# A change to a kernel

A Trainium2 kernel in raw Bass. Each change is traced through the code before it is run; then its result is given, and at the end why.

## The inputs

From the reference program:

~~~python
D_MODEL = 1024
BATCH = 1
SEQ = 256
DEPTH = 2
N_RET_HEADS = 4
RET_HEAD_DIM = 128
RET_WIDTH = N_RET_HEADS * RET_HEAD_DIM
POOL_WINDOWS = (2, 4, 8, 16)
POOL_GROUP_DIM = 128
POOL_WIDTH = len(POOL_WINDOWS) * POOL_GROUP_DIM
MIX_WIDTH = RET_WIDTH + POOL_WIDTH
IN_WIDTH = 4 * RET_WIDTH + POOL_WIDTH
CHUNK = 128
ROPE_BASE = 10000.0
CONV_WIDTH = 31
D_FF = -(-8 * D_MODEL // (3 * 256)) * 256
EPS = 1e-6
N_EVEN = (DEPTH + 1) // 2
N_ODD = DEPTH // 2
N_MIXERS = 2
CONV_WIDTH_2 = 3
HEAD_DIM = 64
N_Q_HEADS = D_MODEL // HEAD_DIM
N_KV_HEADS = 4
GROUP = N_Q_HEADS // N_KV_HEADS
WINDOW = 128
BLOCK = 128
D_FF_2 = ((8 * D_MODEL // 3 + 255) // 256) * 256
QKV_WIDTH = (N_Q_HEADS + 2 * N_KV_HEADS) * HEAD_DIM
N_CONV_LAYERS = (DEPTH + 1) // 2
N_ATTN_LAYERS = DEPTH // 2
_drawn_inputs = setup_inputs
def setup_inputs(seed=0):
    out = dict(first_inputs(seed))
    for name, value in second_inputs(seed + 1).items():
        if name != "x":
            out[name + "_2"] = value
    return out
def setup_inputs(seed=0):
    import zlib
    import numpy as np
    out = dict(_drawn_inputs(seed))
    spreads = {}
    factors = {'conv_b_pw1': 7.315,
     'conv_b_dw': 3.604,
     'conv_ln_b': 7.818,
     'conv_b_pw2': 4.713,
     'attn_q_gain_2': 5.508,
     'attn_k_gain_2': 7.588,
     'attn_sinks_2': 74.83}
    for name, (base, spread) in spreads.items():
        noise = np.random.default_rng([zlib.crc32(name.encode()), seed]).standard_normal(out[name].shape)
        drawn = base * np.exp(spread * noise) if base else spread * noise
        out[name] = __import__('jax').numpy.asarray(drawn.astype(out[name].dtype))
    for name, factor in factors.items():
        out[name] = (out[name] * factor).astype(out[name].dtype)
    return out
~~~

## The kernel

This version passes the check below. Parts that the changes do not touch are left out, as marked.

~~~python
from contextlib import ExitStack
import numpy as np
import concourse.bass as bass
from concourse import mybir
F32 = mybir.dt.float32
F32R = mybir.dt.float32r
I32 = mybir.dt.int32
ALU = mybir.AluOpType
ACT = mybir.ActivationFunctionType
AX = mybir.AxisListType
P = 128
D = 1024
T = 256
KD = D // P
# ... lines 15 to 25 left out
N_RET = 5
# ... lines 27 to 38 left out
C_ID, C_DEC, C_NEG, C_COR, C_MASK = 0, 128, 128 + 1024, 1536, 1600
# ... lines 40 to 49 left out
G_QK, G_V, G_U, G_G, G_MO = 0, 64, 96, 128, 160
# ... lines 51 to 66 left out
def upto(g):
    assert g in MARKS
    return int(MARKED[g])
def stretch(ap, axis, n):
    shape = list(ap.shape)
    shape.insert(axis, n)
    return ap.unsqueeze(axis).broadcast_to(shape)
def halves(ap):
    return ap.rearrange("p (a b) -> p a b", a=2)
# ... lines 76 to 89 left out
RET_ORDER = (4, 5, 6, 7, 0, 1, 2, 3)
LAST_LATE = (0, 1, 2, 3, 4, 5, 6, 8, 9, 10, 11, 12, 13, 14, 7, 15)
# ... lines 92 to 117 left out
    before = {key: order[n - 4] if n >= 4 else (("s", 2, 0), ("x", 0, 0), ("x", 1, 0), ("w", 1, 0))[n]
              for n, key in enumerate(order)}
# ... lines 120 to 130 left out
        self.sem, self.n = sem, 0
# ... lines 132 to 135 left out
def model_kernel(nc, w, poolw, xT, pos, cols, rows, consts, shifts, out):
    ctx = ExitStack()
    with ctx:
        def sb(name, shape, dt=F32):
            return ctx.enter_context(nc.sbuf_tensor(name, shape, dt))
        def sem(name):
            return ctx.enter_context(nc.semaphore(name))
# ... lines 143 to 146 left out
        x2 = sb("x2", [P, KD, 2, T], F32R)
        f2 = sb("f2", [P, KF, 2, T], F32R)
        xh, xl, fh, fl = x2[:, :, 0, :], x2[:, :, 1, :], f2[:, :, 0, :], f2[:, :, 1, :]
# ... lines 150 to 155 left out
        rbc = sb("rbc", [P, T])
# ... lines 157 to 160 left out
        st = sb("st", [P, 6, 2])
# ... lines 162 to 164 left out
        banks = ctx.enter_context(nc.psum_tensor("banks", [P, 8, 512], F32))
        ident = cst[:, C_ID:C_ID + P]
# ... lines 167 to 169 left out
        s_hi, s_lo, s_tiles = sem("hi"), sem("lo"), sem("tiles")
# ... lines 171 to 174 left out
        s_dg, s_spread, s_rbc = sem("dg"), sem("spread"), sem("rbc")
        s_fh, s_fl = sem("fh"), sem("fl")
        dv, pl = Own(sem("dve_own")), Own(sem("pool_own"))
        def colv(name, i):
            return col[:, COLS[name] + i:COLS[name] + i + 1]
        def scratch(off, n):
            return scr[:, off:off + n]
# ... lines 182 to 224 left out
        def early_hi(e, k):
            e.wait_ge(s_first[max(k // 2 + 1, min(k, 1)) if k else 0], 16)
            e.activation(early_half(hi_t, k), early_raw(k), ACT.Copy).then_inc(s_hi if k % 2 else s_hi_half, 1)
        def early_lo(e, k):
            e.wait_ge(s_hi if k % 2 else s_hi_half, k // 2 + 1)
            e.tensor_tensor(early_half(lo_t, k), early_raw(k), early_half(hi_t, k).bitcast(F32),
                            ALU.subtract).then_inc(s_lo if k % 2 else s_lo_half, 1)
        def split_hi(e, p):
            arrived(e, p)
            if p >= RING:
                e.wait_ge(s_tiles, upto(8 * (p - RING) + 7))
            e.activation(hi_t[:, p % RING, :], raw_of(p), ACT.Copy).then_inc(s_hi, 1)
        def split_lo(e, p):
            if p >= RING:
                e.wait_ge(s_tiles, upto(8 * (p - RING) + 7))
            e.wait_ge(s_hi, p + 1)
            e.tensor_tensor(lo_t[:, p % RING, :], raw_of(p), hi_t[:, p % RING, :].bitcast(F32),
                            ALU.subtract).then_inc(s_lo, 1)
# ... lines 243 to 251 left out
        def act_xh(e, i, k):
            if i:
                e.wait_ge(s_h, h_done(i, k))
            e.activation(xh[:, k, :], h[:, k, :], ACT.Copy, scale=gain(i, k)).then_inc(s_xh, 1)
        def dve_xl(e, i, k):
            e.wait_ge(s_xh, x_done(i, k))
            e.scalar_tensor_tensor(xl[:, k, :], h[:, k, :], gain(i, k), xh[:, k, :].bitcast(F32), ALU.mult,
                                   ALU.subtract).then_inc(s_xl, 1)
        def act_square(e, i, k):
            two = i == 4
            for n, (dst, by) in enumerate(((ssum, {}), (ssum2, {"scale": colv("fin_g", k)}))[:1 + two]):
# ... lines 263 to 286 left out
        def tile(e, g, dst, k, parts, first, last, arrives=None):
            slot, r = piece(e, g)
            c = slice(r * P, (r + 1) * P)
            if r == 0:
                e.wait_ge(s_hi, g // 8 + 1)
            if arrives:
                e.wait_ge(*arrives[0])
            e.matmul(dst, hi_t[:, slot, c], parts[:, k, 0, :], start=first, stop=False, skip_group_check=True)
            if arrives:
                e.wait_ge(*arrives[1])
            e.matmul(dst, hi_t[:, slot, c], parts[:, k, 1, :], start=False, stop=False, skip_group_check=True)
            if r == 0:
                e.wait_ge(s_lo, g // 8 + 1)
            m = e.matmul(dst, lo_t[:, slot, c], parts[:, k, 0, :], start=False, stop=last, skip_group_check=True)
            if g in MARKS:
                m.then_inc(s_tiles, 1)
        def broad_run(e, g, to, ks, parts, last_k, arrives=None, order=None, low_to=None, low_first=False):
            n = len(to)
            def high():
                for j in order or range(n):
# ... lines 307 to 312 left out
                    m = e.matmul(halves(banks[:, to[j], :]), hi_t[:, slot, r * P:(r + 1) * P], parts[:, ks[j], :, :],
                                 start=ks[j] == 0 and not low_first, stop=low_first and ks[j] == last_k, skip_group_check=True)
                    if low_first and g + j in MARKS:
                        m.then_inc(s_tiles, 1)
                if low_to is not None:
                    m.then_inc(s_high_sums, 1)
            def low():
                own = low_to is not None
                for j in range(n):
                    slot, r = piece(e, g + j)
                    if r == 0:
                        e.wait_ge(s_lo, (g + j) // 8 + 1)
                    m = e.matmul(banks[:, low_to if own else to[j], 0:T], lo_t[:, slot, r * P:(r + 1) * P], parts[:, ks[j], 0, :],
                                 start=(own or low_first) and ks[j] == 0, stop=not low_first and ks[j] == last_k,
                                 skip_group_check=True)
                    if not low_first and g + j in MARKS:
                        m.then_inc(s_tiles, 1)
            if low_first:
                low()
                high()
            else:
                high()
                low()
        def strip(e, g, dsts, k, first, last, arrives=None):
            slot, r = piece(e, g)
            c = slice(r * P, (r + 4) * P)
            for i in range(2):
                t = slice(i * P, (i + 1) * P)
                if r == 0 and i == 0:
                    e.wait_ge(s_hi, g // 8 + 1)
                if arrives and i == 0:
                    e.wait_ge(*arrives[0])
                e.matmul(dsts[i], xh[:, k, t], hi_t[:, slot, c], start=first, stop=False, skip_group_check=True)
                if arrives and i == 0:
                    e.wait_ge(*arrives[1])
                e.matmul(dsts[i], xl[:, k, t], hi_t[:, slot, c], start=False, stop=False, skip_group_check=True)
                if r == 0 and i == 0:
                    e.wait_ge(s_lo, g // 8 + 1)
                m = e.matmul(dsts[i], xh[:, k, t], lo_t[:, slot, c], start=False, stop=last, skip_group_check=True)
            if g + 3 in MARKS:
                m.then_inc(s_tiles, 1)
        def x_of(i, k):
            return (s_xh, x_done(i, k)), (s_xl, x_done(i, k))
        def f_of(s, n):
            return (s_fh, f_done(s, n)), (s_fl, f_done(s, n))
# ... lines 358 to 366 left out
        def dve_mean(e, i):
            e.wait_ge(s_col_sums, i + 1)
            m = e.tensor_scalar(st[:, 0, :], banks[:, rms_bank(i), 0:2], 1.0 / D, EPS, ALU.mult, ALU.add)
            if i == 4:
                m = e.tensor_scalar(st[:, 2, :], banks[:, rms_bank(i), 2:4], 1.0 / D, None, ALU.mult)
            m.then_inc(s_mean, 1)
        def pool_pow(e, i):
            e.wait_ge(s_mean, i + 1)
            e.tensor_tensor(st[:, 1, :], st[:, 0, :], mh[:, 0:2], ALU.pow).then_inc(s_pow, 1)
        def dve_dg(e, i):
            e.wait_ge(s_pow, i + 1)
            for n in range(4 if i == 4 else 2):
                src = st[:, 3 if i == 4 and n < 2 else 1, n % 2:n % 2 + 1]
                e.tensor_scalar(dg4[:, n, :], ident, src, None, ALU.mult).then_inc(s_dg, 1)
# ... lines 381 to 385 left out
        def dve_rbc(e, i):
            e.wait_ge(s_spread, RBC_AT[i] + 1)
            e.tensor_copy(rbc[:, :], banks[:, rms_bank(i), 0:T]).then_inc(s_rbc, 1)
# ... lines 389 to 391 left out
        t_ring = [scratch(n * 512, 512) for n in range(3)]
        s_ring = [scratch(1536 + n * T, T) for n in range(2)]
        m_ring = [scratch(2048 + n * T, T) for n in range(2)]
        b_ring = [scratch(2560 + n * 512, 512) for n in range(2)]
        def pair_of(u, half):
            return banks[:, PAIRS[u % 3]:PAIRS[u % 3] + 2, half * T:(half + 1) * T]
        def pe_ffn(e, f):
            i, g0, s = 2 * f + 1, G_FFN[f], 2 * f + 1
            both = [PAIRS[v] + t for v in range(WIDE) for t in range(2)]
            for first, n in ((0, 2), (2, 2), (4, 2), (6, 1), (7, 1)):
                broad_run(e, g0 + 4 * first, both * n, [k for k in range(first, first + n) for _ in both], x2, KD - 1,
                          lambda k: x_of(i, k))
            for u in range(WIDE, KF):
# ... lines 405 to 408 left out
                broad_run(e, g0 + 16 * u, [PAIRS[u % 3]] * KD + [PAIRS[u % 3] + 1] * KD, [*range(KD), *range(KD)], x2, KD - 1,
# ... lines 410 to 418 left out
        def dve_ffn(e, f):
# ... lines 420 to 423 left out
            def low(u):
                e.wait_ge(s_fh, f_done(s, u))
                e.tensor_tensor(fl[:, u, :], m_ring[u % 2], fh[:, u, :].bitcast(F32), ALU.subtract).then_inc(s_fl, 1)
            def add(u):
                e.wait_ge(s_side, KF * f + u + 1)
                e.tensor_tensor(halves(t_ring[u % 3]), pair_of(u, 0), halves(b_ring[u % 2]), ALU.add).then_inc(s_up, 1)
# ... lines 430 to 436 left out
            for u in range(KF):
# ... lines 438 to 441 left out
                both = halves(t_ring[u % 3])
                e.wait_ge(s_up, KF * f + u + 1)
                e.tensor_tensor(both, both, stretch(rbc[:, :], 1, 2), ALU.mult).then_inc(s_scaled, 1)
                if u == KF - 1:
# ... lines 446 to 448 left out
                    low(u - 1)
                    low(u)
# ... lines 451 to 453 left out
                if u:
                    gate(u - 1)
                    lo_to(e, c + (11 if u > 1 else 3))
                    low(u - 1)
            for n in range(KD):
# ... lines 459 to 462 left out
                else:
                    e.wait_ge(s_tiles, upto(c - 1))
# ... lines 465 to 468 left out
                if n == KD - 1:
# ... lines 470 to 472 left out
                    e.wait_ge(s_tiles, upto(c - 1))
# ... lines 474 to 482 left out
        def act_ffn(e, f):
            i, g0, s = 2 * f + 1, G_FFN[f], 2 * f + 1
            def high(u):
                e.wait_ge(s_gated, KF * f + u + 1)
                e.activation(fh[:, u, :], m_ring[u % 2], ACT.Copy).then_inc(s_fh, 1)
            def side(u):
                e.wait_ge(s_tiles, upto(g0 + 16 * max(u, 1) + 15))
                if u >= 2:
                    e.wait_ge(s_up, KF * f + u - 1)
                e.activation(halves(b_ring[u % 2]), pair_of(u, 1), ACT.Copy).then_inc(s_side, 1)
# ... lines 493 to 495 left out
            for u in range(KF):
# ... lines 497 to 505 left out
                e.activation(s_ring[u % 2], t_ring[u % 3][:, 0:T], ACT.Silu).then_inc(s_silu, 1)
# ... lines 507 to 528 left out
        def pe_out_blocks(e, s, g0, n_outer, order, first, last):
            for b in range(first, last):
                pe_out_block(e, s, g0, n_outer, order, b % 8, b // 8)
# ... lines 532 to 535 left out
        def dve_out(e, s, g0, n_outer, bias=None):
# ... lines 537 to 541 left out
            for pair in range(4):
                c = g0 + 8 * n_outer + (8 - n_outer) * (2 * pair + 2)
                lo_to(e, c)
                e.wait_ge(s_tiles, upto(c - 1))
                ps = banks[:, OUT_BANKS[pair], :]
                if bias is None:
                    both = h[:, 2 * pair:2 * pair + 2, :]
                    e.tensor_tensor(both, halves(ps), both, ALU.add).then_inc(s_h, 1)
                else:
                    for j in (2 * pair, 2 * pair + 1):
                        e.scalar_tensor_tensor(h[:, j, :], ps[:, (j % 2) * T:(j % 2 + 1) * T], colv(bias, j), h[:, j, :],
# ... lines 553 to 570 left out
        def act_start(e):
            e.dma_start(col[:, 0:FIRST_COLS], cols[:, 0:FIRST_COLS]).then_inc(s_col0, 16)
            e.wait_ge(s_one, 1)
            e.activation(st[:, 5, 0:1], one[:, 0:1], ACT.Copy)
# ... lines 575 to 585 left out
        def dve_start(e):
# ... lines 587 to 595 left out
            n = dv.mark(e.tensor_scalar(w1, w0, colv("inv", 0), None, ALU.mult))
# ... lines 597 to 599 left out
            n = dv.mark(e.tensor_scalar(kk, kk, MAGIC, None, ALU.subtract))
# ... lines 601 to 613 left out
            e.tensor_scalar(w0, w0, PI_IN, -PI_IN, ALU.min, ALU.max).then_inc(s_angle, 1)
        def pool_start(e):
            for k in range(KD):
                if k % 2 == 0:
                    e.wait_ge(s_x[k // 2], 16)
                if k == 0:
                    pl.mark(e.tensor_tensor(ssum[:, :], h[:, 0, :], h[:, 0, :], ALU.mult))
                    continue
                m = pl.mark(e.tensor_tensor(sq[:, k % 2, :], h[:, k, :], h[:, k, :], ALU.mult))
                e.wait_ge(pl.sem, m)
                if k > 1:
                    e.wait_ge(s_ssum, k - 1)
                e.tensor_tensor(ssum[:, :], ssum[:, :], sq[:, k % 2, :], ALU.add).then_inc(s_ssum, 1)
        UPW = 16 + T
# ... lines 628 to 634 stand in the diff
        tb = [scratch(R0 + 1024 + n * 512, 512) for n in range(2)]
        R1 = R0 + 2048
# ... lines 637 to 652 stand in the diff
            half, at = k % 2, k // 2 + 1
            dsts = [banks[:, v, t * T:(t + 1) * T] for v in range(2) for t in range(2)]
            cols_of = [slice((4 * half + j) * P, (4 * half + j + 1) * P) for j in range(4)]
            e.wait_ge(s_hi if half else s_hi_half, at)
            e.wait_ge(s_xh, x_done(0, k))
            for j in range(4):
                e.matmul(dsts[j], hi_t[:, k // 2, cols_of[j]], x2[:, k, 0, :], start=k == 0 and j % 2 == 0, stop=False,
                         skip_group_check=True)
            e.wait_ge(s_xl, x_done(0, k))
            for j in range(4):
                e.matmul(dsts[j], hi_t[:, k // 2, cols_of[j]], x2[:, k, 1, :], start=False, stop=False,
                         skip_group_check=True)
            e.wait_ge(s_lo if half else s_lo_half, at)
            for j in range(4):
                m = e.matmul(dsts[j], lo_t[:, k // 2, cols_of[j]], x2[:, k, 0, :], start=False, stop=k == KD - 1,
                             skip_group_check=True)
            if half:
                m.then_inc(s_tiles, 1)
        def pe_retention(e):
            for k in range(KD):
                pe_first_tiles(e, k)
            for u in range(2, 4):
                for t in range(2):
                    for k in range(KD):
                        c = 16 * u + 8 * t + k
                        if c == 48:
                            pe_col_sums(e, 0)
                        if c == 60:
                            pe_spread(e, 0)
                        tile(e, G_QK + c, banks[:, u, t * T:(t + 1) * T], k, x2, k == 0, k == KD - 1)
            for k in range(KD):
                strip(e, G_V + 4 * k, (banks[:, 4, :], banks[:, 5, :]), k, k == 0, k == KD - 1)
            for u in range(2):
                e.wait_ge(s_qk, u + 1)
# ... lines 687 to 702 stand in the diff
            m.then_inc(s_pv, 1)
            for hd in range(4):
                c = slice(hd * P, (hd + 1) * P)
# ... lines 706 to 720 stand in the diff
        def pe_pool(e, half):
            ps = banks[:, half, :]
            e.wait_ge(s_pw, 16)
            e.wait_ge(s_u, half + 1)
            e.wait_ge(s_y, 2 * half + 2)
            for a in range(2):
                gi = 2 * half + a
                m = plain(e, ps[:, a * T:(a + 1) * T], pw[:, gi, :], y_ap[gi])
            m.then_inc(s_pp, 1)
        def pe_head_scores(e, hd):
            ps = banks[:, 4 + hd, :]
            e.wait_ge(s_qk, 3 + hd // 2)
            if hd == 0:
                e.wait_ge(s_v, 2)
            plain(e, ps[:, 0:T], qk[:, 4 + hd, 0:P], qk[:, hd, :])
            plain(e, ps[:, T:T + P], qk[:, 4 + hd, P:T], qk[:, hd, P:T]).then_inc(s_scores, 1)
        def act_retention(e):
            hi_to(e, 35)
            e.wait_ge(s_angle, 2)
            e.activation(sin, w1, ACT.Sin, scale=colv("sgn", 0))
            e.activation(cos, w0, ACT.Sin).then_inc(s_sines, 1)
            for u, c in zip(range(4), (51, 59, 67, 75)):
                hi_to(e, c)
                ps = banks[:, u, :]
                e.wait_ge(s_tiles, upto(16 * max(u, 1) + 15))
                if u >= 2:
# ... lines 747 to 755 stand in the diff
                for a in range(2):
# ... lines 757 to 773 stand in the diff
            e.wait_ge(s_cst, 16)
            dve_dg(e, 0)
            lo_to(e, 60)
            dve_rbc(e, 0)
            e.wait_ge(s_sines, 1)
            e.tensor_tensor(cosr, cos, rbc[:, :], ALU.mult)
            tables = dv.mark(e.tensor_tensor(sinr, sin, rbc[:, :], ALU.mult))
            for u, c in zip(range(4), (63, 67, 71, 75)):
                lo_to(e, c)
                ps = banks[:, u, :]
                e.wait_ge(s_swap, u + 1)
                if u == 0:
                    e.wait_ge(dv.sem, tables)
                e.tensor_tensor(halves(ta[u % 2]), halves(ps), stretch(cosr, 1, 2), ALU.mult)
                n = dv.mark(e.tensor_tensor(halves(tb[u % 2]), halves(tb[u % 2]), stretch(sinr, 1, 2), ALU.mult))
                e.wait_ge(dv.sem, n)
                e.tensor_tensor(qk[:, 2 * u:2 * u + 2, :], halves(ta[u % 2]), halves(tb[u % 2]), ALU.add).then_inc(s_qk, 1)
            lo_to(e, 96)
            e.wait_ge(s_tiles, upto(G_V + 31))
            for a in range(2):
                m = vm[:, 4 * a:4 * a + 4]
                n = dv.mark(e.tensor_reduce(m, by_head(banks[:, 4 + a, :]), AX.X, ALU.add))
                e.wait_ge(dv.sem, n)
                n = dv.mark(e.tensor_scalar(m, m, st[:, 1, a:a + 1], 1.0 / P, ALU.mult, ALU.mult))
                e.wait_ge(dv.sem, n)
                e.scalar_tensor_tensor(by_head(vt[:, a, :]), by_head(banks[:, 4 + a, :]), st[:, 1, a:a + 1],
                                       stretch(m, 2, P), ALU.mult, ALU.subtract).then_inc(s_v, 1)
            for u in range(2):
                c = G_U + 16 * (u + 1)
                lo_to(e, c)
                e.wait_ge(s_tiles, upto(c - 1))
                e.tensor_tensor(up[:, 2 * u:2 * u + 2, 16:UPW], halves(banks[:, u, :]), stretch(rbc[:, :], 1, 2),
                                ALU.mult).then_inc(s_u, 1)
            e.wait_ge(s_qk, 4)
            for gi in range(4):
                e.wait_ge(s_win, gi + 1)
                e.scalar_tensor_tensor(y_ap[gi], wide[(0, 0, 1, 1)[gi]][:, 16:UPW], 1.0 / (2 << gi), up[:, gi, 16:UPW],
                                       ALU.mult, ALU.subtract).then_inc(s_y, 1)
            e.wait_ge(s_y, 4)
            def masked(hd):
                e.wait_ge(s_scores, hd + 1)
                ps = banks[:, 4 + hd, :]
                dec = cst[:, C_DEC + T * hd:C_DEC + T * hd + T]
                e.tensor_tensor(sT[:, hd, 0:T], ps[:, 0:T], dec, ALU.mult)
                e.tensor_tensor(sT[:, hd, T:T + P], ps[:, T:T + P], dec[:, 0:P], ALU.mult).then_inc(s_sT, 1)
            def pooled_low(half):
                e.wait_ge(s_fh, f_done(0, 2 * half + 1))
                for a in range(2):
# ... lines 822 to 841 stand in the diff
                e.wait_ge(s_osq, a + 1)
                n = dv.mark(e.tensor_reduce(gst[:, 4 * a:4 * a + 4], by_head(osq[a]), AX.X, ALU.add))
            e.wait_ge(dv.sem, n)
# ... lines 845 to 865 stand in the diff
            pool_pow(e, 0)
            read = {0: 0, 1: 0}
            at = 0
            e.wait_ge(s_cst, 16)
            for gi in range(4):
                e.wait_ge(s_u, gi // 2 + 1)
                cur = up[:, gi, :]
                for s in range(gi + 1):
                    sh = 1 << s
                    low = 2 * sh - 1
                    dst = wide[at % 2]
                    if read[at % 2]:
                        e.wait_ge(s_y, read[at % 2])
                    e.wait_ge(pl.sem, pl.n)
                    pl.mark(e.tensor_tensor(dst[:, low:UPW], cur[:, low:UPW], cur[:, low - sh:UPW - sh], ALU.add))
# ... lines 881 to 887 left out
            e.wait_ge(s_gmean, 1)
            e.tensor_tensor(gst[:, 8:16], gst[:, 0:8], mh[:, 0:8], ALU.pow).then_inc(s_gpow, 1)
        US_C, SW, NU = 288, 284, 3
        u_r = [scratch(n * US_C, US_C) for n in range(NU)]
        C0 = NU * US_C
        ct_r = [scratch(C0 + n * 512, 512) for n in range(2)]
        cs_r = [scratch(C0 + 1024 + n * T, T) for n in range(2)]
        C1 = C0 + 1024 + 2 * T
        dw = scratch(C1, 8 * T).rearrange("p (a b) -> p a b", a=8)
        C2 = C1 + 8 * T
        NQ = 4
        dsq = scratch(C2, NQ * T).rearrange("p (a b) -> p a b", a=NQ)
        sum_q = scratch(C2 + NQ * T, T)
        C3 = C2 + (NQ + 1) * T
        NS = 3
        stack = [scratch(C3 + n * 4 * SW, 4 * SW).rearrange("p (a b) -> p a b", a=4) for n in range(NS)]
        C4 = C3 + NS * 4 * SW
        diags = [scratch(C4 + n * PIECE, PIECE).rearrange("p (a b c) -> p a b c", a=4, b=8) for n in range(NS)]
# ... lines 906 to 917 left out
        def c_pair(u, half):
            return banks[:, CPAIRS[u % 3]:CPAIRS[u % 3] + 2, half * T:(half + 1) * T]
# ... lines 920 to 939 left out
        def pe_conformer(e):
            for u in range(KD):
# ... lines 942 to 947 left out
                broad_run(e, G_PW1 + 16 * u, [CPAIRS[u % 3]] * KD + [CPAIRS[u % 3] + 1] * KD, [*range(KD), *range(KD)], x2, KD - 1,
# ... lines 949 to 976 left out
            pe_out_blocks(e, 2, G_PW2, N_CONF, range(KD), 0, 8 * N_CONF)
# ... lines 978 to 995 left out
        def act_conformer(e):
# ... lines 997 to 1004 left out
            for u in range(KD):
                c = G_PW1 + 16 * (u + 1)
                hi_to(e, c)
                e.wait_ge(s_tiles, upto(c - 1))
                if u:
                    e.wait_ge(s_cup, u)
                e.activation(halves(cb), c_pair(u, 1), ACT.Copy).then_inc(s_cside, 1)
                if u < KD - 1:
                    hi_to(e, c + 3)
                for v in ((), (0, 1))[u == 1] if u < 2 else (u,):
# ... lines 1015 to 1017 left out
                    e.activation(cs_r[v % 2], ct_r[v % 2][:, T:2 * T], ACT.Sigmoid,
                                 bias=colv("b_pw1", 8 + v)).then_inc(s_sig, 1)
# ... lines 1020 to 1028 left out
            e.activation(cs_r[0][:, 0:1], cs_r[0][:, 0:1], ACT.Silu)
            e.wait_ge(s_cstat, 1)
            for j in range(KD):
# ... lines 1032 to 1034 left out
                if j >= NQ:
                    e.wait_ge(s_fl, f_done(2, j - NQ))
                e.activation(dsq[:, j % NQ, :], dw[:, j, :], ACT.Silu, scale=colv("ln_g", j),
                             bias=colv("ln_b", j)).then_inc(s_cz, 1)
                e.wait_ge(s_cz, j + 1)
                e.activation(fh[:, j, :], dsq[:, j % NQ, :], ACT.Copy).then_inc(s_fh, 1)
        def dve_conformer(e):
            def add(u):
# ... lines 1043 to 1045 left out
                e.tensor_tensor(halves(ct_r[u % 2]), c_pair(u, 0), halves(cb), ALU.add).then_inc(s_cup, 1)
            def scale(u):
                both = halves(ct_r[u % 2])
                e.wait_ge(s_cup, u + 1)
                if u < KD - 1:
                    e.tensor_tensor(both, both, stretch(rbc[:, :], 1, 2), ALU.mult).then_inc(s_cscaled, 1)
                    return
                e.tensor_tensor(both[:, 1, :], both[:, 1, :], rbc[:, :], ALU.mult).then_inc(s_cscaled, 1)
                n = dv.mark(e.tensor_tensor(both[:, 0, :], both[:, 0, :], rbc[:, :], ALU.mult))
                e.wait_ge(dv.sem, n)
            def glu(u):
# ... lines 1057 to 1061 left out
                e.scalar_tensor_tensor(u_r[u % NU][:, 30:30 + T], ct_r[u % 2][:, 0:T], colv("b_pw1", u), cs_r[u % 2],
                                       ALU.add, ALU.mult).then_inc(s_cu, 1)
            def diagonals(u):
# ... lines 1065 to 1067 left out
                e.tensor_tensor(diags[u % NS].rearrange("p a b c -> p (a b) c"), stretch(mask, 1, 32), stretch(by_tap, 2, 32),
                                ALU.mult).then_inc(s_diag, 1)
            def take(u):
                ps = banks[:, CONV_BANKS[u % 2], 0:T]
                e.wait_ge(s_conv, u + 1)
                if u < 2:
                    e.tensor_scalar(dw[:, u, :], ps, colv("b_dw", u), None, ALU.add).then_inc(s_dw, 1)
                else:
                    e.scalar_tensor_tensor(dw[:, u, :], ps, colv("b_dw", u), shift, ALU.add, ALU.subtract).then_inc(s_dw, 1)
# ... lines 1077 to 1091 left out
            scale(0)
            scale(1)
# ... lines 1094 to 1096 left out
            for u in range(2, KD):
# ... lines 1098 to 1100 left out
                scale(u)
# ... lines 1102 to 1111 left out
                if u == 5:
# ... lines 1113 to 1115 left out
                    e.tensor_tensor(dw[:, 0:2, :], dw[:, 0:2, :], stretch(shift, 1, 2), ALU.subtract).then_inc(s_cen, 1)
# ... lines 1117 to 1138 left out
            n = dv.mark(e.tensor_scalar(st[:, 2:4, :], ps[:, 0:4].rearrange("p (a b) -> p a b", a=2), 1.0 / D, None, ALU.mult))
            e.wait_ge(dv.sem, n)
            n = dv.mark(e.tensor_tensor(st[:, 4, :], st[:, 2, :], st[:, 2, :], ALU.mult))
            e.wait_ge(dv.sem, n)
            e.scalar_tensor_tensor(st[:, 0, :], st[:, 3, :], EPS, st[:, 4, :], ALU.add, ALU.subtract).then_inc(s_cmean, 1)
            for a in range(2):
                m = e.tensor_scalar(dg4[:, a, :], ident, st[:, 2, a:a + 1], None, ALU.mult)
            m.then_inc(s_cdg, 1)
            e.wait_ge(s_cpow, 1)
            for a in range(2):
                m = e.tensor_scalar(dg4[:, 2 + a, :], ident, st[:, 1, a:a + 1], None, ALU.mult)
            m.then_inc(s_cdg, 1)
            for j in range(KD):
# ... lines 1152 to 1154 left out
                n = dv.mark(e.tensor_tensor(dw[:, j, :], dw[:, j, :], banks[:, NORM_BANKS[0], 0:T], ALU.subtract))
# ... lines 1156 to 1158 left out
                if j:
                    low(e, j - 1)
            low(e, KD - 1)
        def low(e, j):
            e.wait_ge(s_fh, f_done(2, j))
            e.tensor_tensor(fl[:, j, :], dsq[:, j % NQ, :], fh[:, j, :].bitcast(F32), ALU.subtract).then_inc(s_fl, 1)
        def pool_conformer(e):
            e.wait_ge(s_fl, f_done(1, KF - 1))
# ... lines 1167 to 1169 left out
            e.tensor_tensor(st[:, 1, :], st[:, 0, :], mh[:, 0:2], ALU.pow).then_inc(s_cpow, 1)
        US = 8 + T
        su_r = [scratch(n * US, US) for n in range(2)]
        S0 = 2 * US
        sb_r = [scratch(S0 + n * T, T) for n in range(2)]
        sc_r = [scratch(S0 + 2 * T + n * T, T) for n in range(2)]
        sy_r = [scratch(S0 + 4 * T + n * T, T) for n in range(2)]
        r1b = scratch(SCR - T, T)
        s_spad, s_sc1, s_su, s_stap, s_sy, s_sgate, s_res = (
            sem("spad"), sem("sc1"), sem("su"), sem("stap"), sem("sy"), sem("sgate"), sem("res"))
        def pe_short(e):
            for u in range(16):
# ... lines 1182 to 1185 left out
                for t in range(2 - u % 2):
                    for k in range(KD):
                        half, of = divmod(LAST_LATE[8 * t + k], KD) if u == 0 else (t, k)
                        c = 24 * j + 16 * (u % 2) + 8 * half + of
# ... lines 1190 to 1193 left out
                        tile(e, G_CI + c, banks[:, SHORT_BANKS[u % n_banks], half * T:(half + 1) * T], of, x2,
                             of == 0 and (u > 0 or half == 0), of == KD - 1, x_of(4, of) if u == 0 else None)
            e.wait_ge(s_su, KD)
            e.wait_ge(s_sc1, KD)
            pe_out_blocks(e, 4, G_CO, N_SHORT, range(KD), 0, 8 * N_SHORT)
# ... lines 1199 to 1204 left out
        def act_short(e):
            for u in range(16):
                j = u // 2
                hi_to(e, short_c(u))
                if u % 2 == 0:
# ... lines 1210 to 1212 left out
                    e.activation(sy_r[j % 2], su_r[j % 2][:, 6:6 + T], ACT.Copy, scale=colv("w_c3", j)).then_inc(s_stap, 1)
                else:
                    hi_to(e, short_c(u) + 3)
                    e.wait_ge(s_sgate, j + 1)
                    e.activation(fh[:, j, :], sc_r[j % 2], ACT.Copy).then_inc(s_fh, 1)
        def dve_short(e):
# ... lines 1219 to 1224 left out
            n = dv.mark(e.tensor_copy(rbc[:, :], banks[:, RMS_BANK, T:2 * T]))
            e.wait_ge(dv.sem, n)
            e.tensor_tensor(rb2[:, :], rbc[:, :], rbc[:, :], ALU.mult).then_inc(s_rbc, 1)
            e.wait_ge(s_rbc, RBC_AT[4] + 1)
            for u in range(16):
# ... lines 1230 to 1233 left out
                e.wait_ge(s_tiles, upto(G_CI + 24 * j + (15, 23)[u % 2]))
                if u % 2 == 0:
# ... lines 1236 to 1243 left out
                    n = dv.mark(e.scalar_tensor_tensor(y, ub[:, 7:7 + T], colv("w_c3", 8 + j), y, ALU.mult, ALU.add))
                    e.wait_ge(dv.sem, n)
                    e.scalar_tensor_tensor(y, ub[:, 8:8 + T], colv("w_c3", 16 + j), y, ALU.mult, ALU.add).then_inc(s_sy, 1)
                else:
                    e.tensor_tensor(sc_r[j % 2], ps[:, 0:T], rbc[:, :], ALU.mult).then_inc(s_sc1, 1)
# ... lines 1249 to 1253 left out
                    e.wait_ge(s_fh, f_done(4, j))
                    e.tensor_tensor(fl[:, j, :], sc_r[j % 2], fh[:, j, :].bitcast(F32), ALU.subtract).then_inc(s_fl, 1)
                    e.scalar_tensor_tensor(h[:, j, :], h[:, j, :], colv("fin_g", j), r1b, ALU.mult, ALU.mult).then_inc(s_res, 1)
            e.wait_ge(s_res, KD)
        def pool_short(e):
            e.wait_ge(s_fl, f_done(3, KF - 1))
# ... lines 1260 to 1262 left out
            n = pl.mark(e.tensor_tensor(st[:, 3, :], st[:, 0, :], mh[:, 0:2], ALU.pow))
# ... lines 1264 to 1272 left out
            e.tensor_tensor(st[:, 1, :], st[:, 3, :], st[:, 5, :], ALU.mult).then_inc(s_pow, 1)
# ... lines 1274 to 1285 left out
        qg = scratch(A2 + 24, 1)
        roots = [scratch(A2 + 32 + 32 * n, 32) for n in range(3)]
        sqb = [scratch(A2 + 128 + 512 * n, 512) for n in range(2)]
# ... lines 1289 to 1298 left out
        def att_bank(e, *key):
            before = ATT_BEFORE[key]
            if before is not None:
# ... lines 1302 to 1306 left out
                elif what == "v":
                    e.wait_ge(s_fl, f_done(6, p))
# ... lines 1309 to 1319 left out
        def pe_project(e, g0, dst, i, middle=None):
            for k in range(KD):
                if middle and k in middle:
                    middle[k]()
                strip(e, g0 + 4 * k, dst, k, k == 0, k == KD - 1, x_of(i, k) if g0 == G_S1 else None)
        def pe_q_transposes(e, t):
            e.wait_ge(s_qn, (2, 4, 4, 6)[t])
            ps = att_bank(e, "t", t, 0)
            for g in range(2):
                for a in range(2):
                    tt = 2 * t + g
                    src = qn[:, a, tt * P:(tt + 1) * P] if tt < 6 else qv[:, a, (tt - 6) * P:(tt - 5) * P]
                    m = e.transpose(ps[:, (2 * g + a) * P:(2 * g + a + 1) * P], src, ident)
            m.then_inc(s_tq, 1)
        def pe_k_transposes(e):
            e.wait_ge(s_kd, 4)
            for half in range(2):
                ps = banks[:, 4 + half, :]
                for g in range(2):
                    for a in range(2):
                        n = 2 * half + g
                        m = e.transpose(ps[:, (2 * g + a) * P:(2 * g + a + 1) * P], kd[:, a, n * P:(n + 1) * P], ident)
                m.then_inc(s_tk, 1)
        def pe_att_scores(e, p):
# ... lines 1344 to 1347 left out
            for part in range(2):
                for odd in range(2):
                    r = slice(64 * odd, 64 * odd + 64)
# ... lines 1351 to 1355 left out
        def pe_weigh(e, p):
            e.wait_ge(s_div, p + 1)
            for odd in range(2):
                ps = att_bank(e, "w", p, odd)
                for part in range(3):
                    m = e.transpose(ps[:, part * P:(part + 1) * P], sc[p % 3][:, odd, 1 + part * P:1 + (part + 1) * P], ident)
# ... lines 1362 to 1375 left out
        def pe_attention(e):
# ... lines 1377 to 1391 left out
            for p in range(1, 8):
# ... lines 1393 to 1396 left out
                pe_out_blocks(e, 6, G_WO, N_ATT, range(KD), 7 * (p - 1), 7 * (p - 1) + 4)
# ... lines 1398 to 1400 left out
                pe_out_blocks(e, 6, G_WO, N_ATT, range(KD), 7 * (p - 1) + 4, min(7 * p, 8 * N_ATT))
            pe_out_rest(e, 6, G_WO, N_ATT, range(KD))
        def act_q_copy(e, t):
            e.wait_ge(s_tq, t + 1)
            e.activation(qT[:, 2 * t:2 * t + 2, :], halves(banks[:, ATT_BANK["t", t, 0], :]), ACT.Copy,
                         scale=qg).then_inc(s_qT, 1)
# ... lines 1407 to 1414 left out
        def act_weights(e, p):
            for odd in range(2):
# ... lines 1417 to 1419 left out
                e.activation(pT[p % 2][:, odd, :], banks[:, ATT_BANK["w", p, odd], 0:384], ACT.Copy).then_inc(s_pT, 1)
        def act_values(e, p):
            e.wait_ge(s_val, p + 1)
            e.activation(fh[:, p, :], banks[:, ATT_BANK["v", p, 0], 0:T], ACT.Copy).then_inc(s_fh, 1)
        def act_attention(e):
            def strip_squares(c, bs):
                e.wait_ge(s_tiles, upto((G_S1, G_S2)[c] + 31))
                for a in range(2):
                    if c:
                        e.wait_ge(s_nms, 2 * c + a - 1)
                    e.activation(sqb[a], banks[:, bs[a], :], ACT.Square, scale=st[:, 1, a:a + 1]).then_inc(s_nsq, 1)
# ... lines 1431 to 1434 left out
            for half in range(2):
                e.wait_ge(s_tk, half + 1)
                e.activation(kT[:, 2 * half:2 * half + 2, :], halves(banks[:, 4 + half, :]), ACT.Copy,
                             scale=colv("k_g", 0)).then_inc(s_kT, 1)
# ... lines 1439 to 1450 left out
            e.wait_ge(s_tiles, upto(G_S3 + 31))
            e.activation(qv[:, 0, 256:512], banks[:, 0, 256:512], ACT.Copy, scale=st[:, 1, 0:1]).then_inc(s_vv[0], 1)
            e.activation(qv[:, 0, 0:256], banks[:, 0, 0:256], ACT.Copy, scale=st[:, 1, 0:1]).then_inc(s_qv[0], 1)
# ... lines 1454 to 1476 left out
        def dve_attention(e):
# ... lines 1478 to 1483 left out
            def normed(c, a, dst, src, first, width):
                r = roots[c][:, 16 * a + 8 + first:16 * a + 8 + first + width]
                return e.scalar_tensor_tensor(dst, heads(src), st[:, 1, a:a + 1], stretch(r, 2, 64), ALU.mult, ALU.mult)
# ... lines 1487 to 1492 left out
            e.wait_ge(s_fl, f_done(5, KF - 1))
            e.tensor_scalar(qg, colv("q_g", 0), 0.125, None, ALU.mult).then_inc(s_qg, 1)
# ... lines 1495 to 1516 left out
            e.wait_ge(s_tiles, upto(G_S3 + 31))
            e.tensor_scalar(qv[:, 1, 256:512], banks[:, 1, 256:512], st[:, 1, 1:2], None, ALU.mult).then_inc(s_vv[1], 1)
            e.tensor_scalar(qv[:, 1, 0:256], banks[:, 1, 0:256], st[:, 1, 1:2], None, ALU.mult).then_inc(s_qv[1], 1)
# ... lines 1520 to 1527 left out
            for p in range(2, 8):
# ... lines 1529 to 1534 left out
                if p == 2:
                    for a in range(2):
                        src = heads(qv[:, a, 0:256])
                        e.wait_ge(s_npow, 5 + a)
                        e.tensor_tensor(src, src, stretch(roots[2][:, 16 * a + 8:16 * a + 12], 2, 64),
# ... lines 1540 to 1566 left out
        def dve_values(e, p):
            e.wait_ge(s_fh, f_done(6, p))
            e.tensor_tensor(fl[:, p, :], banks[:, ATT_BANK["v", p, 0], 0:T], fh[:, p, :].bitcast(F32),
                            ALU.subtract).then_inc(s_fl, 1)
        def pool_attention(e):
            def sinks(p):
# ... lines 1573 to 1576 left out
                e.tensor_copy(sc[p % 3][:, :, 0:386:385], stretch(row[:, 2 * p:2 * p + 2], 2, 2)).then_inc(s_sink, 1)
# ... lines 1578 to 1615 left out
        def _(e):
            act_start(e)
            act_retention(e)
            act_out(e, 0, G_MO, N_RET)
# ... lines 1620 to 1630 left out
        def _(e):
            dve_start(e)
            dve_retention(e)
            dve_out(e, 0, G_MO, N_RET)
# ... lines 1635 to 1655 left out
def kernel(**inputs):
# ... lines 1657 to 1661 left out
    def tiles(w):
        k, n = w.shape
        return w.reshape(k // 128, 128, n // 128, 128).transpose(1, 2, 0, 3)
    def strips(w):
        k, n = w.shape
        return w.reshape(k // 128, 128, n // 512, 512).transpose(1, 2, 0, 3)
    def flat(t):
        return t.reshape(128, -1)
    def wide(t, n):
        return _np.concatenate([flat(t[:, 0:n].transpose(0, 2, 1, 3)), flat(t[:, n:])], axis=1)
    def outer(w, order, n):
        t = tiles(w)[:, :, list(order), :]
        return _np.concatenate([flat(t[:, :, 0:n].transpose(0, 2, 1, 3)), flat(t[:, :, n:])], axis=1)
    def mixed(*parts):
        t = _np.stack(parts, axis=2)
        return t.reshape(128, -1, *t.shape[3:])
    w_in = a["ret_w_in"][0]
    c_in = a["conv_w_in_2"][0]
    qkv = a["attn_w_qkv_2"][0]
    pw1 = a["conv_w_pw1"][0]
    gu2 = a["ffn_w_gate_up_2"]
# ... lines 1683 to 1689 stand in the diff
    parts += [flat(mixed(tiles(c_in[:, 0:1024]), tiles(c_in[:, 2048:3072]), tiles(c_in[:, 1024:2048]))),
              outer(a["conv_w_out_2"][0], range(8), N_SHORT)]
    parts += ffn(gu2[0][:, 0:2816], gu2[0][:, 2816:], a["ffn_w_down_2"][0])
    parts += [*[flat(strips(t)) for t in (_np.concatenate([qkv[:, 1024:1280], qkv[:, 0:256]], axis=1), qkv[:, 256:768],
              _np.concatenate([qkv[:, 768:1024], qkv[:, 1280:1536]], axis=1))], outer(a["attn_w_o_2"][0], range(8), N_ATT)]
    parts += ffn(gu2[1][:, 0:2816], gu2[1][:, 2816:], a["ffn_w_down_2"][1])
    w = _np.concatenate(parts, axis=1)
    w = _np.ascontiguousarray(w.reshape(128, -1, CHUNK).transpose(1, 0, 2))
    def column(v):
        return _np.asarray(v).reshape(-1, 128).T
    taps = _np.concatenate([a["conv_w_dw"][0], _np.zeros((1, 1024), _np.float32)])
    taps = taps.reshape(8, 4, 8, 4, 32).transpose(1, 4, 2, 3, 0).reshape(128, 256)
    f = _np.float32(10000.0) ** (-_np.arange(64, dtype=_np.float32) / _np.float32(64))
# ... lines 1703 to 1718 left out
    for hd in range(4):
        lg = _np.log1p(-(2.0 ** (-5.0 - hd)))
        c[:, C_DEC + 256 * hd:C_DEC + 256 * hd + 256] = _np.where(
# ... lines 1722 to 1739 left out
~~~

## The check

Each version is built for the chip and then run in the instruction-level simulator with its race detector on. The run must end, and the outputs must be finite and agree with the reference within bounds. A version can fail by a data race, a semaphore race, a deadlock, NaN or inf, wrong values, a read of memory that it has not written, or a refusal by the build. The simulator fills memory that was never written with NaN and refuses most reads of bytes that still belong to an earlier tile. The race detector takes semaphore waits and drains, with what follows from them, as order. Queue order serves between TensorE's matmuls and transposes, except in the row-tile case below; on another engine it does not order a compute instruction's write after an earlier compute instruction's read, whatever the distance. It also counts as data races, when nothing orders them, two engines on one PSUM bank and 32-partition quadrant, reads included; two matmuls from different row tiles of one tiling mode into one bank and quadrant; and two Pool instructions in which different Q7 cores both read or both write the same 16 partitions, the cores being counted from each operand's start partition. A wait on an engine's compute instruction covers its earlier compute instructions. Most reads of SBUF or PSUM bytes last written under another tensor's name are refused, padding included.

## Change 1, to the kernel above

~~~diff
--- before.py
+++ after.py
@@ -628,7 +628,7 @@
         cosr, sinr = scratch(4 * T, T), scratch(5 * T, T)
         qk = scratch(6 * T, 8 * T).rearrange("p (a b) -> p a b", a=8)
         vt = scratch(14 * T, 4 * T).rearrange("p (a b) -> p a b", a=2)
-        gs = scratch(18 * T, 4 * T).rearrange("p (a b) -> p a b", a=4)
+        gs = scratch(18 * T, 4 * T).rearrange("p (a b) -> p a b", a=2)
         up = scratch(22 * T, 4 * UPW).rearrange("p (a b) -> p a b", a=4)
         R0 = 22 * T + 4 * UPW
         ta = [scratch(R0 + n * 512, 512) for n in range(2)]
@@ -637,16 +637,16 @@
         sT = scratch(R1, 4 * 384).rearrange("p (a b) -> p a b", a=4)
         wide = [scratch(R1, UPW), scratch(R1 + UPW, UPW)]
         y_ap = [cos, sin, cosr, sinr]
-        oT = qk[:, 0:4, :]
         on = qk[:, 4:8, :].rearrange("p (a c) b -> p a (c b)", a=2)
         osq = tb
+        TURN_BANKS = (0, 1, 6, 7)
         vm = scratch(2 * T, 8)
         gst = up[:, 0, 0:16]
         assert R1 + 4 * 384 <= SCR
         s_swap, s_qk, s_v, s_u, s_win, s_y = sem("swap"), sem("qk"), sem("v"), sem("u"), sem("win"), sem("y")
-        s_scores, s_sT, s_g, s_gs, s_pv, s_pp = sem("scores"), sem("sT"), sem("g"), sem("gs"), sem("pv"), sem("pp")
-        s_osq, s_gmean, s_gpow, s_on, s_turned, s_o = (
-            sem("osq"), sem("gmean"), sem("gpow"), sem("on"), sem("turned"), sem("o"))
+        s_scores, s_sT, s_gs, s_pv, s_pp = sem("scores"), sem("sT"), sem("gs"), sem("pv"), sem("pp")
+        s_osq, s_gmean, s_gpow, s_on, s_turned = (
+            sem("osq"), sem("gmean"), sem("gpow"), sem("on"), sem("turned"))
         def by_head(ap):
             return ap.rearrange("p (a b) -> p a b", b=P)
         def pe_first_tiles(e, k):
@@ -687,16 +687,13 @@
                 for t in range(2):
                     for k in range(KD):
                         tile(e, G_U + 16 * u + 8 * t + k, banks[:, u, t * T:(t + 1) * T], k, x2, k == 0, k == KD - 1)
-            for u in range(2):
-                e.wait_ge(s_qk, u + 3)
-                for t in range(2):
-                    for k in range(KD):
-                        c = 16 * u + 8 * t + k
-                        tile(e, G_G + c, banks[:, 2 + u, t * T:(t + 1) * T], k, x2, k == 0, k == KD - 1)
-                        if c % 8 == 3:
-                            pe_head_scores(e, c // 8)
-                        if c in (12, 24):
-                            pe_pool(e, c // 24)
+            e.wait_ge(s_qk, 4)
+            for k in range(KD):
+                strip(e, G_G + 4 * k, (banks[:, 2, :], banks[:, 3, :]), k, k == 0, k == KD - 1)
+                if k % 2 == 0:
+                    pe_head_scores(e, k // 2)
+                if k in (3, 5):
+                    pe_pool(e, k // 5)
             for hd in range(4):
                 e.wait_ge(s_sT, max(hd + 1, 3))
                 m = plain(e, banks[:, 6, hd * P:(hd + 1) * P], sT[:, hd, 0:P], vt[:, 0, hd * P:(hd + 1) * P])
@@ -706,15 +703,16 @@
                 plain(e, banks[:, 7, c], sT[:, hd, P:T], vt[:, 0, c], True, False)
                 m = plain(e, banks[:, 7, c], sT[:, hd, T:T + P], vt[:, 1, c], False, True)
             m.then_inc(s_pv, 1)
-            e.wait_ge(s_g, 2)
-            pe_out_blocks(e, 0, G_MO, N_RET, RET_ORDER, 0, 20)
+            e.wait_ge(s_gs, 1)
+            pe_out_blocks(e, 0, G_MO, N_RET, RET_ORDER, 0, 2)
+            e.wait_ge(s_gs, 2)
+            pe_out_blocks(e, 0, G_MO, N_RET, RET_ORDER, 2, 20)
             for pr in range(2):
+                e.wait_ge(s_on, 8)
                 e.wait_ge(s_fl, f_done(0, 2 * pr + 1))
                 for hd in (2 * pr, 2 * pr + 1):
                     for a in range(2):
-                        e.wait_ge(s_on, a + 1)
-                        m = e.transpose(banks[:, pr, (2 * (hd % 2) + a) * P:(2 * (hd % 2) + a + 1) * P],
-                                        on[:, a, hd * P:(hd + 1) * P], ident)
+                        m = e.transpose(banks[:, TURN_BANKS[hd], a * P:(a + 1) * P], on[:, a, hd * P:(hd + 1) * P], ident)
                 m.then_inc(s_turned, 1)
             pe_out_blocks(e, 0, G_MO, N_RET, RET_ORDER, 20, 40)
             pe_out_rest(e, 0, G_MO, N_RET, RET_ORDER)
@@ -747,9 +745,6 @@
                     e.wait_ge(s_qk, u - 1)
                 e.activation(tb[u % 2][0:64], ps[64:128], ACT.Copy)
                 e.activation(tb[u % 2][64:128], ps[0:64], ACT.Copy).then_inc(s_swap, 1)
-            def gates(u):
-                e.wait_ge(s_g, u + 1)
-                e.activation(gs[:, 2 * u:2 * u + 2, :], halves(ta[u]), ACT.Silu).then_inc(s_gs, 1)
             for half in range(2):
                 hi_to(e, G_G + 12 + 12 * half)
                 e.wait_ge(s_pp, half + 1)
@@ -757,17 +752,18 @@
                     gi = 2 * half + a
                     e.activation(fh[:, 4 + gi, :], banks[:, half, a * T:(a + 1) * T], ACT.Copy,
                                  scale=colv("pool_s", gi)).then_inc(s_fh, 1)
-                if half == 0:
-                    gates(0)
             hi_to(e, G_G + 32)
+            e.wait_ge(s_tiles, upto(G_G + 31))
+            for a in range(2):
+                e.activation(gs[:, a, :], banks[:, 2 + a, :], ACT.Silu, scale=st[:, 1, a:a + 1]).then_inc(s_gs, 1)
             for a in range(2):
                 e.wait_ge(s_pv, a + 1)
                 e.activation(osq[a], banks[:, 6 + a, :], ACT.Square).then_inc(s_osq, 1)
-            gates(1)
             hi_to(e, G_MO + 28)
             for hd in range(4):
-                e.wait_ge(s_o, hd + 1)
-                e.activation(fh[:, hd, :], oT[:, hd, :], ACT.Copy).then_inc(s_fh, 1)
+                e.wait_ge(s_turned, hd // 2 + 1)
+                e.activation(fh[:, hd, :], banks[:, TURN_BANKS[hd], 0:T], ACT.Copy,
+                             scale=colv("ret_g", hd)).then_inc(s_fh, 1)
         def dve_retention(e):
             lo_to(e, 48)
             dve_mean(e, 0)
@@ -822,20 +818,14 @@
                     gi = 2 * half + a
                     e.scalar_tensor_tensor(fl[:, 4 + gi, :], banks[:, half, a * T:(a + 1) * T], colv("pool_s", gi),
                                            fh[:, 4 + gi, :].bitcast(F32), ALU.mult, ALU.subtract).then_inc(s_fl, 1)
-            def gates(u):
-                e.wait_ge(s_tiles, upto(G_G + 16 * u + 15))
-                e.tensor_tensor(halves(ta[u]), halves(banks[:, 2 + u, :]), stretch(rbc[:, :], 1, 2),
-                                ALU.mult).then_inc(s_g, 1)
             lo_to(e, G_G + 4)
             masked(0)
             lo_to(e, G_G + 12)
             masked(1)
             pooled_low(0)
-            gates(0)
             lo_to(e, G_G + 20)
             masked(2)
             masked(3)
-            gates(1)
             lo_to(e, G_G + 28)
             pooled_low(1)
             for a in range(2):
@@ -845,21 +835,17 @@
             e.tensor_scalar(gst[:, 0:8], gst[:, 0:8], 1.0 / P, EPS, ALU.mult, ALU.add).then_inc(s_gmean, 1)
             lo_to(e, G_MO + 4)
             e.wait_ge(s_gpow, 1)
-            for a in range(2):
-                e.tensor_tensor(by_head(on[:, a, :]), by_head(banks[:, 6 + a, :]), stretch(gst[:, 8 + 4 * a:12 + 4 * a], 2, P),
-                                ALU.mult).then_inc(s_on, 1)
+            for hd in range(4):
+                c = slice(hd * P, (hd + 1) * P)
+                for a in range(2):
+                    e.wait_ge(s_gs, a + 1)
+                    e.scalar_tensor_tensor(on[:, a, c], banks[:, 6 + a, c], gst[:, 8 + 4 * a + hd:9 + 4 * a + hd], gs[:, a, c],
+                                           ALU.mult, ALU.mult).then_inc(s_on, 1)
             lo_to(e, G_MO + 20)
-            def low(hd):
+            for hd in range(4):
                 e.wait_ge(s_fh, f_done(0, 4 + hd))
-                e.tensor_tensor(fl[:, hd, :], oT[:, hd, :], fh[:, hd, :].bitcast(F32), ALU.subtract).then_inc(s_fl, 1)
-            for hd in range(4):
-                e.wait_ge(s_turned, hd // 2 + 1)
-                e.wait_ge(s_gs, hd // 2 + 1)
-                e.scalar_tensor_tensor(oT[:, hd, :], banks[:, hd // 2, (hd % 2) * T:(hd % 2 + 1) * T], colv("ret_g", hd),
-                                       gs[:, hd, :], ALU.mult, ALU.mult).then_inc(s_o, 1)
-                if hd:
-                    low(hd - 1)
-            low(3)
+                e.scalar_tensor_tensor(fl[:, hd, :], banks[:, TURN_BANKS[hd], 0:T], colv("ret_g", hd),
+                                       fh[:, hd, :].bitcast(F32), ALU.mult, ALU.subtract).then_inc(s_fl, 1)
             lo_to(e, G_MO + 32)
         def pool_retention(e):
             pl.mark(e.memset(up[:, :, 0:16], 0.0))
@@ -1683,7 +1669,7 @@
     def ffn(gate, up, down):
         return [wide(mixed(tiles(gate), tiles(up)), 2 * WIDE), flat(tiles(down))]
     parts = [wide(tiles(w_in[:, 0:1024]), 4), flat(strips(w_in[:, 1024:1536])), flat(tiles(w_in[:, 2048:2560])),
-             flat(tiles(w_in[:, 1536:2048])), outer(a["mix_w_out"][0], (4, 5, 6, 7, 0, 1, 2, 3), N_RET)]
+             flat(strips(w_in[:, 1536:2048])), outer(a["mix_w_out"][0], (4, 5, 6, 7, 0, 1, 2, 3), N_RET)]
     parts += ffn(a["ffn_w_gate"][0], a["ffn_w_up"][0], a["ffn_w_down"][0])
     parts += [flat(mixed(tiles(pw1[:, 0:1024]), tiles(pw1[:, 1024:2048]))), outer(a["conv_w_pw2"][0], range(8), N_CONF)]
     parts += ffn(a["ffn_w_gate"][1], a["ffn_w_up"][1], a["ffn_w_down"][1])
~~~

### Trace

1. Hunks in order.
- `gs` becomes [P, 2, 512], token-major; same bytes.
- `oT`, `s_g`, `s_o` go; `TURN_BANKS = (0, 1, 6, 7)` is added.
- PE gate projection: 32 `tile` calls become 8 `strip` calls into banks 2 and 3, after `s_qk` 4; scores at k = 0, 2, 4, 6; `pe_pool` at k = 3, 5.
- PE: `s_g` 2 becomes `s_gs` 1 before blocks 0..1 and `s_gs` 2 before blocks 2..19; transposes wait `s_on` 8 and go to `TURN_BANKS[hd]`.
- ACT: `gates` removed; Silu reads banks 2, 3 after `s_tiles`; `fh[:, hd]` is copied from the turn banks with `ret_g`.
- DVE: `gates` removed; `on` is written in 8 pieces with `gs`; `fl[:, hd]` is taken from the turn banks.
- Host: the gate weights use `strips`.

2. Marks. `strip` increments only `if g + 3 in MARKS`: indices G_G + 3, 7, ..., 31. The old DVE gates used `upto(G_G + 16 * u + 15)`, so G_G + 15 and G_G + 31 are marks, and the new `upto(G_G + 31)` passes its assert. The ring waits `upto(8 * (p - RING) + 7)` use indices 7 mod 8, and with G_G = 128 these are 135, 143, 151, 159, all of the form g + 3. The definition of MARKS is left out. The count of `s_tiles` is kept for every mark the printed lines use.

3. Layout and numbers. `flat(strips(...))` of a 1024 × 512 matrix gives [128, 1, 8, 512], 4096 columns, as `tiles` did; strip k takes `slice(r * P, (r + 4) * P)` with r = 0 or 4. The output is [token, feature], token half a in bank 2 + a. The per-token scale `st[:, 1, a:a + 1]` is the operand used for `vt` in that layout. `on[:, a, c]` = attention × `gst` × `gs[:, a, c]`, all token-major; `gst[:, 8 + 4 * a + hd]` is the column the old `stretch` gave head hd. `ret_g` is per feature and is applied after the transpose, in hi and lo alike. The product is unchanged.

4. Strip writes to banks 2, 3. Earlier readers are the ACT swap and the DVE `ta` multiply for u = 2, 3. `s_qk` 4 comes from the last DVE add, which followed `e.wait_ge(s_swap, 4)`. Both are covered. `start=first` at k = 0 clears each bank separately, and the scores (banks 4..7) and pool (banks 0, 1) clear other banks only.

5. Can the new interleaving hang? PE order: strip 0, scores 0, strip 1, strip 2, scores 1, strip 3, pool 0, strip 4, scores 2, strip 5, pool 1, strip 6, scores 3, strip 7. Strip 6 needs `s_hi` for piece 19 (g = 152). ACT runs `hi_to(e, G_G + 12)`, waits `s_pp` 1 (PE after strip 3, pieces 16 and 17), then `hi_to(e, G_G + 24)` before `s_pp` 2. `hi_to` is left out; in the old code pool 1 came after tile c = 24, so piece 19 must be supplied before the wait on `s_pp` 2. Pool 1 now comes earlier, which only loosens this. DVE: `lo_to(G_G + 12)` precedes `masked(1)` (PE after strip 2); `lo_to(G_G + 20)` precedes `masked(2)`, which needs scores 2 after strip 4. Lo piece 19 must be issued before `masked(3)`; old scores 3 came after tile c = 27, new after strip 6 (tiles 24..27), the same need. No cycle shows.

6. Silu reads. ACT waits `s_tiles` on strip 7's last matmul; the Trainium skill, "TensorE: Matmul & The Clock Gate", states that matmuls finish in program order, so both banks are complete. `st[:, 1]` was written by `pool_pow`; DVE waited `s_pow`, then raised `s_qk`, which ACT waited on for u ≥ 2. The next writer of `st[:, 1]` follows PE work behind `s_gs` 2. `gs` has no earlier printed user.

7. Out blocks 0..1 after `s_gs` 1 only. If either block writes bank 3, it collides with the Silu of bank 3; banks 0, 1 also need the pooled reads finished. `OUT_BANKS` and `pe_out_block` are left out. The old transposes used banks 0, 1 between blocks 19 and 20 while 6, 7 held attention sums, so four pair banks are 2..5, and b % 8 = 0, 1 is pair 0, a single bank. Whether pair 0 is bank 2 is not printed. Banks 4, 5 were read by `masked`; PE waited `s_sT` 4 at hd = 3.

8. Removed `s_g` 2 wait. It covered DVE up to `gates(1)`: `masked(3)` and `pooled_low(0)`. The first is covered by `s_sT` 4; the second by `s_fl` and `s_on` before any write to bank 0. The old `gates` also stood between nothing and `tb`: `osq = tb` is written by ACT after `s_pv`, behind `s_qk` 4.

9. `on` writes. `on` aliases `qk[:, 4:8]`, last read by the score matmuls; DVE waited `s_scores` 4. The eight pieces are disjoint: a = 0, 1 by hd columns. One tensor input is in PSUM, `gs` and the pointer scalar in SBUF from partition 0: legal. ACT's Squares of banks 6, 7 ended before, through `s_osq` 2. `s_on` ends at 8, the only value PE waits for. DVE needs `s_gs` 2, which ACT raises before the Squares. No hang.

10. Transposes, pr = 0: banks 0, 1, columns 0:256. Readers were ACT pool copies and `pooled_low(0)`, `pooled_low(1)`, both on DVE before the `on` writes and each behind `s_fh`; `s_on` 8 covers them. pr = 1: banks 6, 7, read by ACT Squares and DVE `on` ops, also under `s_on` 8. All four transposes precede `s_turned`.

11. Turn-bank reads. ACT hd = 0 reads bank 0 after `s_turned` 1 while PE writes banks 6, 7. DVE reads bank 0 after `s_fh` `f_done(0, 4)`, the increment of that ACT copy, while ACT reads bank 1. hd = 2: ACT waits `s_turned` 2, bank 6; DVE follows at `f_done(0, 6)` while ACT reads bank 7. The Trainium skill, "PSUM — Partial Sum Buffer", counts two readers on one bank as a collision; four distinct banks avoid it. Increments of `s_fh` and `s_fl` stay at 4 + 4, same order.

12. Next writers of banks 6, 7 and 0, 1. Blocks 20..39 and `pe_out_rest` run while the turn banks are read; their banks and waits are left out. The product needs `fl[:, 3]` (last in `RET_ORDER`), so PE work after it is behind DVE's read of bank 7. The RMS bank lines are not printed; the column sums need the finished `h`, which follows that product.

13. Weighing. No printed line gives a certain fault. The possible one is a bank conflict at blocks 0..1 (step 7), resting on unprinted `OUT_BANKS`. The riskiest visible access is the transpose into banks 6, 7, closed by `e.wait_ge(s_on, 8)`. The version is expected to pass.

Verdict before the run: it passes the check (chance of passing: 77 in 100).

### Result

The version passed the check. It also gave the right result on a Trainium2 chip.

## Why change 1 passed

A near version failed with a data race:

~~~text
PsumBankConflict: PSUM bank conflict (core 0): DVE READ(banks) and the earlier Activation READ(banks) both use PSUM bank 0, partitions 0-31, and nothing orders them: the earlier instruction is Activation instruction #62 and engine DVE is only synchronized with Activation instructions through #61.
Prior Instruction I-964 : ACT Activation wait:S[turned]>=1 out=[dt.float32r@f2_set+512:[[11264, 128], [1, 256]]] in=[dt.float32@banks_set+256:[[4096, 128], [1, 256]], 0, dt.float32@col_set+43:[[412, 128], [1, 1]], 0] func=ActivationFunctionType.Copy  update:S[fh]++1
[cut]
~~~

From that version to this one:

~~~diff
--- before.py
+++ after.py
@@ -640,4 +640,5 @@
         on = qk[:, 4:8, :].rearrange("p (a c) b -> p a (c b)", a=2)
         osq = tb
+        TURN_BANKS = (0, 1, 6, 7)
         vm = scratch(2 * T, 8)
         gst = up[:, 0, 0:16]
@@ -708,10 +709,9 @@
             pe_out_blocks(e, 0, G_MO, N_RET, RET_ORDER, 2, 20)
             for pr in range(2):
+                e.wait_ge(s_on, 8)
                 e.wait_ge(s_fl, f_done(0, 2 * pr + 1))
                 for hd in (2 * pr, 2 * pr + 1):
                     for a in range(2):
-                        e.wait_ge(s_on, 2 * hd + a + 1)
-                        m = e.transpose(banks[:, pr, (2 * (hd % 2) + a) * P:(2 * (hd % 2) + a + 1) * P],
-                                        on[:, a, hd * P:(hd + 1) * P], ident)
+                        m = e.transpose(banks[:, TURN_BANKS[hd], a * P:(a + 1) * P], on[:, a, hd * P:(hd + 1) * P], ident)
                 m.then_inc(s_turned, 1)
             pe_out_blocks(e, 0, G_MO, N_RET, RET_ORDER, 20, 40)
@@ -763,5 +763,5 @@
             for hd in range(4):
                 e.wait_ge(s_turned, hd // 2 + 1)
-                e.activation(fh[:, hd, :], banks[:, hd // 2, (hd % 2) * T:(hd % 2 + 1) * T], ACT.Copy,
+                e.activation(fh[:, hd, :], banks[:, TURN_BANKS[hd], 0:T], ACT.Copy,
                              scale=colv("ret_g", hd)).then_inc(s_fh, 1)
         def dve_retention(e):
@@ -845,5 +845,5 @@
             for hd in range(4):
                 e.wait_ge(s_fh, f_done(0, 4 + hd))
-                e.scalar_tensor_tensor(fl[:, hd, :], banks[:, hd // 2, (hd % 2) * T:(hd % 2 + 1) * T], colv("ret_g", hd),
+                e.scalar_tensor_tensor(fl[:, hd, :], banks[:, TURN_BANKS[hd], 0:T], colv("ret_g", hd),
                                        fh[:, hd, :].bitcast(F32), ALU.mult, ALU.subtract).then_inc(s_fl, 1)
             lo_to(e, G_MO + 32)
~~~

The weakest place is the new pair of readers of the transposed heads: ACT copies `fh[:, hd, :]` and DVE forms `fl[:, hd, :]`, both straight from PSUM. The deciding rule is in the Trainium skill, "PSUM — Partial Sum Buffer": two engines on one bank and quadrant collide, reads included, even on disjoint columns. The message agrees.

The near version put two heads in each bank, `banks[:, hd // 2, (hd % 2) * T:(hd % 2 + 1) * T]`. The prior instruction I-964 reads `banks_set+256`, waits on `turned` ≥ 1 and writes `f2_set+512`: ACT's copy for hd = 1, the second half of bank 0. The DVE read is likely `fl[:, 0, :]`. Its wait `f_done(0, 4)` covers only the copy for hd = 0 (#61), not #62.

`TURN_BANKS = (0, 1, 6, 7)` gives each head its own bank, so `e.wait_ge(s_fh, f_done(0, 4 + hd))` covers ACT's one copy of a transposed head out of that bank. Banks 6 and 7 still hold the attention sums, which all eight `on` writes read; `e.wait_ge(s_on, 8)` holds the transposes until those end (not run without it). The original kernel also packed two heads per bank, but only DVE read them, and ACT copied from `oT` in SBUF.

The trace in hindsight. Step 11 decided it: one bank per head, DVE behind ACT's copy through `s_fh`. Step 10 closed the reuse of banks 6 and 7 with `s_on` 8. Step 13 ranked the transposes as riskiest; the near version broke at step 11's reads.

Steps 2, 5, 7 and 12 rested on left-out lines (`MARKS`, `hi_to`, `lo_to`, `OUT_BANKS`, `pe_out_block`); step 7's banks 2..5 were inferred. The run settles these doubts: the build accepted `upto(G_G + 31)`, the interleaving ended, and the detector found no conflict between blocks 0..1 and the Silu of bank 3, nor on later writes to the turn banks.

To carry over. When a change makes ScalarE and VectorE both read results straight from PSUM in a per-item loop, check which bank each item occupies: a wait on item n's copy does not cover item n + 1's copy from other columns of the same bank. When results move to other banks, find the last readers of those banks and the wait that covers them.
